# A change to a kernel

A Trainium2 kernel in Tile. Each change is traced through the code before it is run; then its result is given, and at the end why.

## The inputs

From the reference program:

~~~python
D_MODEL = 1024
BATCH = 1
SEQ = 512
DEPTH = 2
SSM_GROUP = 16
N_GROUPS = D_MODEL // SSM_GROUP
SSM_STATE = 64
N_HEADS = 16
HEAD_DIM = D_MODEL // N_HEADS
ATTN_DIM = N_HEADS * HEAD_DIM
D_FF = 4 * D_MODEL
Q_BLOCK = 128
N_A_LAYERS = DEPTH // 2
N_B_LAYERS = DEPTH - N_A_LAYERS
RMS_EPS = 1e-6
DT_MIN = 1e-3
DT_MAX = 1e-1
kernel_name = "s5_fox_yoco_hybrid_trunk"
_drawn_inputs = setup_inputs
def setup_inputs(seed: int = 0) -> dict:
    key = jax.random.key(seed)
    ks = jax.random.split(key, 20)
    f32 = jnp.float32
    def nrm(k, shape, scale):
        return scale * jax.random.normal(k, shape, f32)
    x = nrm(ks[0], (BATCH, SEQ, D_MODEL), 1.0)
    mix_norm = 1.0 + nrm(ks[1], (DEPTH, D_MODEL), 0.05)
    mlp_norm = 1.0 + nrm(ks[2], (DEPTH, D_MODEL), 0.05)
    mlp_w1 = nrm(ks[3], (DEPTH, D_MODEL, D_FF), D_MODEL ** -0.5)
    mlp_w2 = nrm(ks[4], (DEPTH, D_FF, D_MODEL), 0.5 * D_FF ** -0.5)
    ssm_log_dt = jax.random.uniform(ks[5], (N_A_LAYERS, N_GROUPS), f32,
                                    math.log(DT_MIN), math.log(DT_MAX))
    ssm_a_re = -0.5 + nrm(ks[6], (N_A_LAYERS, N_GROUPS, SSM_STATE), 0.01)
    ssm_a_im = math.pi * jnp.arange(SSM_STATE, dtype=f32) + nrm(ks[7], (N_A_LAYERS, N_GROUPS, SSM_STATE), 0.01)
    ssm_b_re = nrm(ks[8], (N_A_LAYERS, N_GROUPS, SSM_STATE, SSM_GROUP), (2 * SSM_GROUP) ** -0.5)
    ssm_b_im = nrm(ks[9], (N_A_LAYERS, N_GROUPS, SSM_STATE, SSM_GROUP), (2 * SSM_GROUP) ** -0.5)
    ssm_c_re = nrm(ks[10], (N_A_LAYERS, N_GROUPS, SSM_GROUP, SSM_STATE), (2 * SSM_STATE) ** -0.5)
    ssm_c_im = nrm(ks[11], (N_A_LAYERS, N_GROUPS, SSM_GROUP, SSM_STATE), (2 * SSM_STATE) ** -0.5)
    ssm_d = nrm(ks[12], (N_A_LAYERS, D_MODEL), 1.0)
    ssm_w_glu = nrm(ks[13], (N_A_LAYERS, D_MODEL, 2 * D_MODEL), D_MODEL ** -0.5)
    kv_norm = 1.0 + nrm(ks[14], (D_MODEL,), 0.05)
    w_kvf = nrm(ks[15], (D_MODEL, 2 * ATTN_DIM + N_HEADS), D_MODEL ** -0.5)
    b_f = jax.random.uniform(ks[16], (N_HEADS,), f32, 0.5, 3.0)
    attn_wq = nrm(ks[17], (N_B_LAYERS, D_MODEL, ATTN_DIM), D_MODEL ** -0.5)
    attn_wo = nrm(ks[18], (N_B_LAYERS, ATTN_DIM, D_MODEL), ATTN_DIM ** -0.5)
    final_norm = 1.0 + nrm(ks[19], (D_MODEL,), 0.05)
    return {"x": x, "mix_norm": mix_norm, "mlp_norm": mlp_norm, "mlp_w1": mlp_w1, "mlp_w2": mlp_w2,
            "ssm_log_dt": ssm_log_dt, "ssm_a_re": ssm_a_re, "ssm_a_im": ssm_a_im,
            "ssm_b_re": ssm_b_re, "ssm_b_im": ssm_b_im, "ssm_c_re": ssm_c_re, "ssm_c_im": ssm_c_im,
            "ssm_d": ssm_d, "ssm_w_glu": ssm_w_glu, "kv_norm": kv_norm, "w_kvf": w_kvf, "b_f": b_f,
            "attn_wq": attn_wq, "attn_wo": attn_wo, "final_norm": final_norm}
def setup_inputs(seed=0):
    import zlib
    import numpy as np
    out = dict(_drawn_inputs(seed))
    spreads = {}
    factors = {'ssm_a_re': 8.0,
     'ssm_b_re': 3.267,
     'ssm_b_im': 3.243,
     'ssm_c_re': 3.226,
     'ssm_c_im': 3.295}
    for name, (base, spread) in spreads.items():
        noise = np.random.default_rng([zlib.crc32(name.encode()), seed]).standard_normal(out[name].shape)
        drawn = base * np.exp(spread * noise) if base else spread * noise
        out[name] = __import__('jax').numpy.asarray(drawn.astype(out[name].dtype))
    for name, factor in factors.items():
        out[name] = (out[name] * factor).astype(out[name].dtype)
    return out
~~~

## The kernel

This version passes the check below. Parts that the changes do not touch are left out, as marked.

~~~python
import math
from contextlib import ExitStack
import concourse.bass as bass
import concourse.tile as tile
from concourse import mybir
from concourse.masks import make_identity
F32 = mybir.dt.float32
F32R = mybir.dt.float32r
I32 = mybir.dt.int32
AF = mybir.ActivationFunctionType
ALU = mybir.AluOpType
AX = mybir.AxisListType
PSUM = bass.MemoryType.PSUM
P = 128
SEQ = 512
D = 1024
KT = D // P
FF = 4096
NG = 64
GC = 16
NS = 64
T = 8
NCH = SEQ // T
GB = 8
NB = NG // GB
NH = 16
HD = 64
EPS = 1e-6
MAGIC = 12582912.0
TWO_PI = 2.0 * math.pi
UPTO = None
def body(tc, x, mix_norm, mlp_norm, mlp_w1, mlp_w2, log_dt, a_re, a_im, b_re, b_im,
         c_re, c_im, ssm_d, w_glu, kv_norm, w_kvf, b_f, wq, wo, final_norm, out):
    nc = tc.nc
    V, S, G, TE, DMA = nc.vector, nc.scalar, nc.gpsimd, nc.tensor, nc.sync
    with ExitStack() as ctx:
        cp = ctx.enter_context(tc.tile_pool(name="cp", bufs=1))
        ap_ = ctx.enter_context(tc.tile_pool(name="ap", bufs=9))
        stp = ctx.enter_context(tc.tile_pool(name="stp", bufs=3))
        wqp = ctx.enter_context(tc.tile_pool(name="wqp", bufs=4))
        ps = ctx.enter_context(tc.tile_pool(name="ps", bufs=8, space=PSUM))
        def act_t(name):
            return ap_.tile([P, 2, SEQ], F32R, name=name, tag="act")
        def pst(name):
            return ps.tile([P, 512], F32, name=name, tag="ps")
        ident = cp.tile([P, P], F32, name="ident")
        make_identity(nc, ident)
        ones = cp.tile([P, P], F32, name="ones")
        G.memset(ones, 1.0)
        gl = cp.tile([4 * KT, P], F32, name="gl")
        def rsqrt_mean(pool, ss, n, shape, tagp):
            a = pool.tile(shape, F32, name=tagp + "a", tag=tagp + "a")
            V.tensor_scalar(a, ss, 1.0 / n, EPS, ALU.mult, ALU.add)
            ah = pool.tile(shape, F32, name=tagp + "ah", tag=tagp + "ah")
            V.tensor_scalar(ah, a, -0.5, None, ALU.mult)
            y = pool.tile(shape, F32, name=tagp + "y", tag=tagp + "y")
            yi = y.bitcast(I32)
            V.tensor_scalar(yi, a.bitcast(I32), 1, None, ALU.logical_shift_right)
            V.tensor_scalar(yi, yi, -1.0, float(0x5F3759DF), ALU.mult, ALU.add)
            u = pool.tile(shape, F32, name=tagp + "u", tag=tagp + "u")
            for _ in range(4):
                V.tensor_tensor(u, y, y, op=ALU.mult)
                V.tensor_tensor(u, u, ah, op=ALU.mult)
                V.scalar_tensor_tensor(y, u, 1.5, y, op0=ALU.add, op1=ALU.mult)
            return y
        with ExitStack() as s5c:
            sp = s5c.enter_context(tc.tile_pool(name="sp", bufs=1))
            bp = s5c.enter_context(tc.tile_pool(name="bp", bufs=2))
            dp = s5c.enter_context(tc.tile_pool(name="dp", bufs=4, space=bass.MemoryType.DRAM))
            ldt = sp.tile([P, NG], F32, name="ldt")
            DMA.dma_start(ldt, log_dt[0].partition_broadcast(P))
            at = bp.tile([NG, 2, 2, NS], F32, name="at", tag="z", bufs=1)
# ... lines 73 to 75 left out
            def load_bc(sw):
                bc = wqp.tile([P, 2048], F32, name="bc", tag="wq")
                bcb = bc[0:64].rearrange("g (h e) -> g h e", h=2)
                bcc = bc[64:128].rearrange("g (c h p) -> g c h p", h=2, p=NS)
                for h in range(2):
                    b, c = ((b_re, c_re), (b_im, c_im))[(h + sw) % 2]
                    DMA.dma_start(bcb[:, h, :], b[0].rearrange("g p c -> g (p c)"))
                    DMA.dma_start(bcc[:, :, h, :], c[0])
                bcs.append((bcb, bcc))
            load_bc(0)
            xth = [wqp.tile([P, T // 2, 512], F32, name="xt", tag="wq") for _ in range(2)]
# ... lines 87 to 91 left out
            gbc = bp.tile([P, D], F32, name="gbc", tag="tB", bufs=2)
            DMA.dma_start(gbc, mix_norm[0].partition_broadcast(P))
            load_bc(1)
            def xt(t):
                return xth[t // 4][:, t % 4, :]
            dg = sp.tile([NG, 2, GC], F32, name="dg")
# ... lines 98 to 101 left out
            sg = sp.tile([P, 6], F32, name="sg")
# ... lines 103 to 108 left out
            V.memset(sg[:, 4:5], MAGIC)
            V.memset(sg[:, 3:4], 0.5 * math.pi)
            S.activation(sg[:, 5:6], sg[:, 0:1], AF.Sin)
            jt = sp.tile([P, T + 1], F32, name="jt")
            for m in range(T + 1):
                G.memset(jt[:, m:m + 1], float(m))
            dup = sp.tile([P, 64], F32, name="dup")
            G.tensor_copy(dup[0:64], ident[0:64, 0:64])
            G.tensor_copy(dup[64:128], ident[64:128, 64:128])
            ti = sp.tile([P, 1], I32, name="ti")
# ... lines 119 to 122 left out
            ab = sp.tile([P, 2, NG], F32, name="ab")
            S.activation(ab, pa[:, 0:128].rearrange("p (h g) -> p h g", h=2), AF.Copy)
            are, aim = ab[:, 0, :], ab[:, 1, :]
            def small(name):
                return sp.tile([P, NG], F32, name=name)
            def exp_acc(dst, src):
                n, r, q = small(dst.name + "n"), small(dst.name + "r"), small(dst.name + "q")
                V.tensor_scalar(n, src, 1.0 / math.log(2.0), MAGIC, ALU.mult, ALU.add)
                V.tensor_scalar(n, n, MAGIC, -126.0, ALU.subtract, ALU.max)
                V.tensor_scalar(n, n, 127.0, None, ALU.min)
                V.scalar_tensor_tensor(r, n, -0.693359375, src, op0=ALU.mult, op1=ALU.add)
                V.scalar_tensor_tensor(r, n, 2.12194440e-4, r, op0=ALU.mult, op1=ALU.add)
                V.tensor_scalar(q, r, 1.0 / 5040.0, None, ALU.mult)
                for f in (720.0, 120.0, 24.0, 6.0, 2.0, 1.0):
                    V.scalar_tensor_tensor(q, q, 1.0 / f, r, op0=ALU.add, op1=ALU.mult)
                V.tensor_scalar(n.bitcast(I32), n, 127.0, 8388608.0, ALU.add, ALU.mult)
                V.scalar_tensor_tensor(dst.t, q, 1.0, n, op0=ALU.add, op1=ALU.mult)
            class Dst:
                def __init__(self, name):
                    self.name, self.t = name, small(name)
            def bcast(ap, n):
                return ap.unsqueeze(2).broadcast_to([P, NG, n])
            def brow(ap):
                return ap.unsqueeze(1).broadcast_to([P, NG, ap.shape[-1]])
            def reduce(a, k):
                V.tensor_scalar(k, a, MAGIC, MAGIC, ALU.add, ALU.subtract)
                V.tensor_tensor(a, a, k, op=ALU.subtract)
            dt_ = Dst("dtt")
            exp_acc(dt_, ldt)
            dtt = dt_.t
            ard, th = small("ard"), small("th")
            V.tensor_tensor(th, aim, dtt, op=ALU.mult)
            G.tensor_tensor(ard, are, dtt, op=ALU.mult)
# ... lines 156 to 162 left out
            tmp = [bp.tile([P, 2, NG, T], F32, name="tmp", tag=tg, bufs=nb)
# ... lines 164 to 174 left out
            tA = [sp.tile([P, NG, T], F32, name=f"tA{i}") for i in range(2)]
            rr = Dst("rr")
            exp_acc(rr, ard)
            V.reciprocal(RN[:, :, 0], rr.t)
            G.tensor_copy(RP[:, :, 0], rr.t)
# ... lines 180 to 183 left out
            tk = bp.tile([P, NG, T], F32, name="tk", tag="P2", bufs=2)
            for i, f in ((0, f8), (1, f64)):
                G.tensor_tensor(tA[i], bcast(f, T), brow(jt[:, 0:T]), op=ALU.mult)
                G.tensor_scalar(tk, tA[i], MAGIC, MAGIC, ALU.add, ALU.subtract)
                G.tensor_tensor(tA[i], tA[i], tk, op=ALU.subtract)
            r8 = small("r8")
            G.tensor_copy(r8, RP[:, :, T - 1])
            den, cr, ci, t1 = small("den"), small("cr"), small("ci"), small("t1")
            wr, wi, t2 = small("wr"), small("wi"), small("t2")
# ... lines 193 to 196 left out
            V.tensor_tensor(wr, rr.t, CM[:, :, 0], op=ALU.mult)
            V.tensor_scalar(wr, wr, 1.0, None, ALU.subtract)
            V.tensor_tensor(wi, rr.t, SM[:, :, 0], op=ALU.mult)
# ... lines 200 to 207 left out
            ML = sp.tile([P, 4, NG, T], F32, name="ML")
# ... lines 209 to 214 left out
            V.tensor_tensor(M2, MI, bcast(cr, T), op=ALU.mult)
            V.tensor_tensor(kk, MR, bcast(ci, T), op=ALU.mult)
            V.tensor_tensor(M2, M2, kk, op=ALU.add)
            V.tensor_scalar(M2, M2, sg[:, 0:1], None, ALU.mult)
            V.scalar_tensor_tensor(L1, RP, sg[:, 1:2], CM, op0=ALU.mult, op1=ALU.mult)
            V.scalar_tensor_tensor(L2, RP, -1.0, SM, op0=ALU.mult, op1=ALU.mult)
            XY = sp.tile([P, 4, NG, GC], F32, name="XY")
            gview = gbc.rearrange("p (g c) -> p g c", c=GC)
            for sw in range(2):
                for half in range(2):
                    px = pst("px")
                    for c8 in range(8):
                        c = half * 8 + c8
                        src = bcs[sw][0].rearrange("g h (p c) -> g (h p) c", c=GC)[:, :, c]
                        TE.transpose(px[:, c8 * 64:(c8 + 1) * 64], src, ident[0:64, 0:64])
                    V.tensor_tensor(XY[:, sw, :, half * 8:half * 8 + 8].rearrange("p g c -> p c g"),
                                    px.rearrange("p (c g) -> p c g", g=NG),
                                    gview[:, :, half * 8:half * 8 + 8].rearrange("p g c -> p c g"),
                                    op=ALU.mult)
                for half in range(2):
                    px = pst("px")
                    for c8 in range(8):
                        c = half * 8 + c8
                        TE.transpose(px[:, c8 * 64:(c8 + 1) * 64], bcs[sw][1][:, c], ident[64:128, 64:128])
                    S.activation(XY[:, 2 + sw, :, half * 8:half * 8 + 8].rearrange("p g c -> p c g"),
                                 px.rearrange("p (c g) -> p c g", g=NG), AF.Copy)
            W = {}
            def bm(m, b):
                return m[:, b * GB:(b + 1) * GB, :].unsqueeze(2).broadcast_to([P, GB, GC, T])
            def bx(n, b):
                return XY[:, n, b * GB:(b + 1) * GB, :].unsqueeze(3).broadcast_to([P, GB, GC, T])
            SRC = {"Win": (M1, M2, 0), "Wout": (L1, L2, 2)}
            def a_mul(nm_, b, part):
                m1, m2_, n = SRC[nm_]
                if part == 0:
                    if nm_ == "Win":
                        W[nm_, b] = bp.tile([P, GB, GC, T], F32, name="Win", tag="Win", bufs=3)
                    else:
                        W["TW", b] = wqp.tile([P, 2, GB, GC, T], F32, name="TW", tag="wq")
                        W[nm_, b] = W["TW", b][:, 0]
                    V.tensor_tensor(W[nm_, b], bm(m1, b), bx(n, b), op=ALU.mult)
                else:
                    W["tB", nm_] = bp.tile([P, GB, GC, T], F32, name="tB", tag="tB", bufs=2)
                    V.tensor_tensor(W["tB", nm_], bm(m2_, b), bx(n + 1, b), op=ALU.mult)
            def a_add(nm_, b):
                G.tensor_tensor(W[nm_, b], W[nm_, b], W["tB", nm_], op=ALU.add)
            CS = {}
            def fl(ap):
                return ap.rearrange("p g j -> p (g j)")
            def tables(q):
                gs = slice(q * GB, (q + 1) * GB)
                cs_t = ap_.tile([P, 2, GB, NCH], F32, name="cs", tag="act")
                CS[q] = cs_t
                an = bp.tile([P, GB, T, T], F32, name="an", tag="an", bufs=1)
                kn = bp.tile([P, GB, T, T], F32, name="kn", tag="kn", bufs=1)
                G.tensor_tensor(an, tA[1][:, gs, :].unsqueeze(3).broadcast_to([P, GB, T, T]),
                                tA[0][:, gs, :].unsqueeze(2).broadcast_to([P, GB, T, T]), op=ALU.add)
                af, kf = an.rearrange("p g a b -> p (g a b)"), kn.rearrange("p g a b -> p (g a b)")
                S.activation(kf, af, AF.Identity, bias=sg[:, 4:5])
                V.scalar_tensor_tensor(af, kf, MAGIC, af, op0=ALU.subtract, op1=ALU.subtract)
                S.activation(fl(cs_t[:, 1]), af, AF.Sin, scale=sg[:, 2:3])
                S.activation(kf, af, AF.Abs)
                S.activation(fl(cs_t[:, 0]), kf, AF.Sin, scale=-TWO_PI, bias=sg[:, 3:4])
            with tc.high_priority():
                ss = sp.tile([P, T], F32, name="ss")
                junk = bp.tile([P, 512], F32, name="junk", tag="P3", bufs=2)
                for t in range(T):
                    S.activation(junk, xt(t), AF.Square, accum_out=ss[:, t:t + 1])
                pn = pst("pn")
                for h in range(2):
                    TE.matmul(pn[h * 64:(h + 1) * 64, 0:T], dup, ss, start=True, stop=True)
                rx = rsqrt_mean(sp, pn[:, 0:T], float(D), [P, T], "rx")
                xsh = [ap_.tile([P, GB, GC, T], F32, name="xs", tag="act") for _ in range(4)]
                for q in range(4):
                    for t in range(T):
                        src = xt(t)[:, q * P:q * P + P].rearrange("p (g c) -> p g c", c=GC)
                        if t % 2:
                            S.activation(xsh[q][:, :, :, t], src, AF.Copy, scale=rx[:, t:t + 1])
                        else:
                            G.tensor_scalar(xsh[q][:, :, :, t], src, rx[:, t:t + 1], None, ALU.mult)
            tf = sp.tile([P, 1], F32, name="tf")
            V.tensor_scalar(ti, ti, T - 1, None, ALU.bitwise_and)
            V.tensor_copy(tf, ti)
            mask = sp.tile([P, GC, T], F32, name="mask")
            V.tensor_scalar(mask, jt[:, 0:T].unsqueeze(1).broadcast_to([P, GC, T]), tf, None, ALU.is_ge)
            drep = sp.tile([NG, GC, T], F32, name="drep")
# ... lines 301 to 306 left out
            Uall = sp.tile([P, NG, NCH], F32, name="Uall")
            def make_u(b):
                hs = slice((b // 4) * 64, (b // 4) * 64 + 64)
                pu = pst("pu")
                for g in range(GB):
                    TE.transpose(pu[:, g * 64:(g + 1) * 64], xsh[b % 4][hs, g], ident[hs, hs])
                S.activation(Uall[:, b * GB:(b + 1) * GB, :], pu.rearrange("p (g j) -> p g j", g=GB), AF.Copy)
            def g2(name, bufs=1):
                return bp.tile([P, GB, NCH], F32, name=name, tag=name, bufs=bufs)
            WT, TP, DD, DS, DEC, PP, YU, YZ = {}, {}, {}, {}, {}, {}, {}, {}
            Z = []
            def b_pw(b):
                WT[b] = bp.tile([P, GB, P], F32, name="WinT", tag="WinT", bufs=2)
                for hf in range(2):
                    pw = pst("pw")
                    for g4 in range(4):
                        TE.transpose(pw[:, g4 * P:(g4 + 1) * P], W["Win", b][:, hf * 4 + g4], ident)
                    S.activation(WT[b][:, hf * 4:hf * 4 + 4, :], pw.rearrange("p (g c) -> p g c", g=4), AF.Copy)
            def b_pt(b):
                TP[b] = [pst("pt") for _ in range(2)]
                for g in range(GB):
                    TE.matmul(TP[b][g // 4][:, (g % 4) * P:(g % 4 + 1) * P], W["Win", b][:, g], W["Wout", b][:, g],
                              start=True, stop=True)
            def b_toep(b):
                Toep = W["TW", b][:, 1].rearrange("p g c t -> p g (c t)")
                for hf in range(2):
                    V.tensor_tensor(Toep[:, hf * 4:hf * 4 + 4, :], TP[b][hf].rearrange("p (g c) -> p g c", g=4),
                                    mask.rearrange("p c t -> p (c t)").unsqueeze(1).broadcast_to([P, 4, P]),
                                    op=ALU.mult)
                TP[b] = Toep
            def swap(dst, src):
                DMA.dma_start(dst[0:64], src[64:128])
                DMA.dma_start(dst[64:128], src[0:64])
            def c_dec(b):
                DEC[b] = g2("dec")
                S.activation(DEC[b], r8[:, b * GB:(b + 1) * GB].unsqueeze(2).broadcast_to([P, GB, NCH]), AF.Copy)
                G.memset(DEC[b][:, :, NCH - 1:NCH], 0.0)
            def c_pd(b):
                pd = pst("pd")
                for g in range(GB):
                    TE.matmul(pd[:, g * 64:(g + 1) * 64], WT[b][:, g], Uall[:, b * GB + g, :],
                              start=True, stop=True)
                DD[b], DS[b] = g2("dd", 2), g2("ds", 2)
                S.activation(fl(DD[b]), pd, AF.Copy)
                swap(DS[b], DD[b])
            def c_cos(b):
                G.tensor_tensor(DD[b], DD[b], CS[b][:, 0], op=ALU.mult)
            def c_scan(b):
                V.tensor_tensor(DS[b], DS[b], CS[b][:, 1], op=ALU.mult)
                V.tensor_tensor(DD[b], DD[b], DS[b], op=ALU.add)
                tz = bp.tile([P, GB * NCH + 1], F32, name="tz", tag="tz", bufs=1)
                V.memset(tz[:, 0:1], 0.0)
                V.tensor_tensor_scan(tz[:, 1:GB * NCH + 1], fl(DD[b]), fl(DEC[b]), 0.0, op0=ALU.add, op1=ALU.mult)
                tzs = tz[:, 0:GB * NCH].rearrange("p (g j) -> p g j", g=GB)
                P1, P2, P3 = g2("P1", 2), g2("P2", 2), g2("P3", 2)
                V.tensor_tensor(P2, tzs, CS[b][:, 1], op=ALU.mult)
                swap(P3, P2)
                G.tensor_tensor(P1, tzs, CS[b][:, 0], op=ALU.mult)
                PP[b] = (P1, P3)
            def c_padd(b):
                G.tensor_tensor(PP[b][0], PP[b][0], PP[b][1], op=ALU.add)
            def d_ud(b):
                gs = slice(b * GB, (b + 1) * GB)
                YU[b] = g2("UD", 2)
                G.tensor_tensor(YU[b], Uall[:, gs, :], Dk[:, gs].unsqueeze(2).broadcast_to([P, GB, NCH]),
                                op=ALU.mult)
            def d_py(b):
                py = pst("py")
                for g in range(GB):
                    cs = slice(g * 64, (g + 1) * 64)
                    TE.matmul(py[:, cs], TP[b][:, g], Uall[:, b * GB + g, :], start=True, stop=False)
                    TE.matmul(py[:, cs], W["Wout", b][:, g], PP[b][0][:, g, :], start=False, stop=True)
                YZ[b] = py
            def d_yv(b):
                V.tensor_tensor(YU[b], YZ[b].rearrange("p (g j) -> p g j", g=GB), YU[b], op=ALU.add)
                yz = bp.tile([P, T, NCH], F32, name="yz", tag="yz", bufs=2)
                scr = dp.tile([GB, P, NCH], F32, name="scr", tag="scr")
                DMA.dma_start(scr.rearrange("g q j -> q g j"), YU[b])
                DMA.dma_start(yz, scr.rearrange("g (c t) j -> (g c) t j", t=T))
                YZ[b] = yz
            def e_gelu(b):
                z = bp.tile([P, SEQ], F32, name="z", tag="z", bufs=1)
                S.activation(z.rearrange("p (j t) -> p t j", t=T), YZ[b], AF.Gelu_apprx_tanh)
                zt = act_t("zt")
                Z.append(zt)
                S.activation(zt[:, 0], z, AF.Copy)
                V.tensor_tensor(zt[:, 1], z, zt[:, 0].bitcast(F32), op=ALU.subtract)
            def on(fn, b, *a):
                if 0 <= b < NB:
                    fn(*(a[:1] + (b,) + a[1:]) if a else (b,))
            for b in range(2):
                a_mul("Win", b, 0)
                a_mul("Win", b, 1)
                a_add("Win", b)
                a_mul("Wout", b, 0)
                a_mul("Wout", b, 1)
                a_add("Wout", b)
                if b == 0:
                    make_u(0)
                    b_pw(0)
                    b_pt(0)
                    b_toep(0)
                    c_dec(0)
            make_u(4)
            for b in range(NB):
                tables(b)
                if b not in (0, 4):
                    make_u(b)
            ENG = {mybir.EngineType.PE, mybir.EngineType.DVE, mybir.EngineType.Activation, mybir.EngineType.Pool}
            with tc.manual_schedule(engines=ENG):
                for n in range(NB + 2):
                    on(c_pd, n)
                    on(c_padd, n - 1)
                    on(d_ud, n)
                    on(c_cos, n)
                    on(b_pw, n + 1)
                    on(a_mul, n + 2, "Win", 0)
                    on(a_mul, n + 2, "Win", 1)
                    on(a_add, n + 2, "Win")
                    on(b_pt, n + 1)
                    on(d_py, n - 1)
                    on(a_mul, n + 2, "Wout", 0)
                    on(a_mul, n + 2, "Wout", 1)
                    on(a_add, n + 2, "Wout")
                    on(c_scan, n)
                    on(b_toep, n + 1)
                    on(d_yv, n - 1)
                    on(c_dec, n + 1)
                    on(e_gelu, n - 2)
        pg = pst("pg")
        TE.transpose(pg[:, 0:4 * KT], gl, ident[0:4 * KT, 0:4 * KT])
        gains = cp.tile([P, 4, KT], F32, name="gains")
        V.tensor_copy(gains, pg[:, 0:4 * KT].rearrange("p (i k) -> p i k", i=4))
        def dump(tiles):
            for k in range(KT):
                zz = stp.tile([P, SEQ], F32, name="zz", tag="zz")
                V.tensor_copy(zz, tiles[k])
                DMA.dma_start(out[0].rearrange("t (k p) -> k p t", p=P)[k], zz)
        if UPTO == "z":
            for k in range(KT):
                zz = stp.tile([P, SEQ], F32, name="zz", tag="zz")
# ... lines 448 to 450 left out
        hp = ctx.enter_context(tc.tile_pool(name="hp", bufs=1))
        m2 = ctx.enter_context(tc.tile_pool(name="m2", bufs=2))
        kvp = ctx.enter_context(tc.tile_pool(name="kvp", bufs=1))
        def act2_t(name):
            return m2.tile([P, 2, SEQ], F32R, name=name, tag="act2", bufs=8)
        def tmp_t(name, bufs=4):
            return m2.tile([P, SEQ], F32, name=name, tag="tmp", bufs=bufs)
        def wchunk(w, r0, c0):
            st = stp.tile([P, 4, 256], F32, name="st", tag="st")
            DMA.dma_start(st, w[r0:r0 + 512, c0:c0 + 256].rearrange("(k p) n -> p k n", p=P))
            wt = wqp.tile([P, 2, 4, 256], F32R, name="wt", tag="wq")
            S.activation(wt[:, 0], st, AF.Copy)
            V.tensor_tensor(wt[:, 1], st, wt[:, 0].bitcast(F32), op=ALU.subtract)
            return wt
        PASSES = ((0, 0), (0, 1), (1, 0))
        def gemm_pair(w, r0, c0, acts, pts):
            for _ in gemm_pieces(w, r0, c0, acts, pts):
                pass
        def gemm_pieces(w, r0, c0, acts, pts):
            for kh in range(2):
                wt = wchunk(w, r0 + kh * 512, c0)
                for m in range(2):
                    yield
                    n = 0
                    for k in range(4):
                        for a, b in PASSES:
                            TE.matmul(pts[m], wt[:, a, k, m * P:(m + 1) * P], acts[kh * 4 + k][:, b],
                                      start=(kh == 0 and n == 0), stop=(kh == 1 and n == 11))
                            n += 1
        def split_act(dst, src):
            S.activation(dst[:, 0], src, AF.Copy)
            V.tensor_tensor(dst[:, 1], src, dst[:, 0].bitcast(F32), op=ALU.subtract)
        def split_gain(dst, k, gi):
            g = gains[:, gi, k:k + 1]
            S.activation(dst[:, 0], hT[:, k, :], AF.Copy, scale=g)
            V.scalar_tensor_tensor(dst[:, 1], hT[:, k, :], g, dst[:, 0].bitcast(F32),
                                   op0=ALU.mult, op1=ALU.subtract)
        class Norm:
            def __init__(self):
                self.ss = None
            def add(self, k):
                sq = tmp_t("sq")
                S.activation(sq, hT[:, k, :], AF.Square)
                if self.ss is None:
                    self.ss = m2.tile([P, SEQ], F32, name="ssum", tag="ssum", bufs=1)
                    G.tensor_copy(self.ss, sq)
                else:
                    G.tensor_tensor(self.ss, self.ss, sq, op=ALU.add)
            def finish(self, bc=True):
# ... lines 500 to 511 left out
                rbc = m2.tile([P, SEQ], F32, name="rbc", tag="rbc", bufs=1)
                S.activation(rbc, pb, AF.Copy)
                return rv, rbc
        hT = hp.tile([P, KT, SEQ], F32, name="hT")
        for h in range(2):
            xr = []
            for i in range(2):
                xr.append(m2.tile([P, 2, 512], F32, name="xr", tag="pT", bufs=2))
# ... lines 520 to 526 left out
        H = []
# ... lines 528 to 547 left out
        def mlp(layer, H, rbc, after):
            for q in range(4):
                A = []
# ... lines 551 to 570 left out
        HK, HQ = [], []
        nm = Norm()
        def after0(m):
            nm.add(m)
            h = act2_t("hk")
            split_gain(h, m, 1)
            HK.append(h)
# ... lines 578 to 586 left out
        wf = m2.tile([P, KT, NH], F32, name="wf", tag="tmp", bufs=4)
        DMA.dma_start(wf, w_kvf[:, 2 * D:2 * D + NH].rearrange("(k p) n -> p k n", p=P))
        wfp = wqp.tile([P, 2, KT, P], F32R, name="wfp", tag="wq")
# ... lines 590 to 594 left out
        bft = m2.tile([P, 1], F32, name="bft", bufs=1)
# ... lines 596 to 605 left out
        V.tensor_tensor(fx, pf, rbc, op=ALU.mult)
# ... lines 607 to 612 left out
        V.tensor_tensor(fa, fx, fa, op=ALU.add)
# ... lines 614 to 616 left out
        NF = kvp.tile([P, SEQ], F32R, name="NF")
# ... lines 618 to 620 left out
        sel = kvp.tile([P, NH], F32R, name="sel")
# ... lines 622 to 624 left out
        identr = kvp.tile([P, P], F32R, name="identr")
        V.tensor_copy(identr, ident)
        mneg = m2.tile([P, P], F32, name="mneg", tag="tmp", bufs=4)
        G.memset(mneg, 0.0)
        G.affine_select(mneg, mneg, pattern=[[-1, P]], compare_op=ALU.is_ge, fill=-float(2 ** 100),
                        base=0, channel_multiplier=1)
        mneg_r = kvp.tile([P, P], F32R, name="mneg_r")
        V.tensor_copy(mneg_r, mneg)
        VT, KTt, QT, OT = {}, {}, {}, []
        def v_chunk(cc):
            VT[cc] = kvp.tile([P, 4, 4, 2, HD], F32R, name="vt", tag="vt", bufs=2)
# ... lines 636 to 650 left out
        def k_chunk(cc):
            pk = [pst("pk") for _ in range(2)]
            yield from gemm_pieces(w_kvf, 0, cc * 256, HK, pk)
            for j in range(2):
                t = tmp_t("kq")
                V.tensor_tensor(t, pk[j], rbc, op=ALU.mult)
                KTt[cc * 2 + j] = act_t("kt")
                split_act(KTt[cc * 2 + j], t)
        def q_chunk(cc):
            pk = [pst("pk") for _ in range(2)]
            yield from gemm_pieces(wq[0], 0, cc * 256, HQ, pk)
            for j in range(2):
                t = tmp_t("kq")
                V.scalar_tensor_tensor(t, pk[j], HD ** -0.5, rbc, op0=ALU.mult, op1=ALU.mult)
                QT[cc * 2 + j] = kvp.tile([P, 2, SEQ], F32R, name="qt", tag="qt", bufs=8)
                split_act(QT[cc * 2 + j], t)
        def run(*gens):
            for g in gens:
                for _ in g:
                    pass
        def st_s(hd, i):
# ... lines 672 to 682 left out
            mx = m2.tile([P, 3], F32, name="mx", tag="mx", bufs=6)
            V.tensor_reduce(mx[:, 0:1], psx[:, 0:n], AX.X, ALU.max, negate=True)
            pb_ = m2.tile([P, SEQ], F32, name="prob", tag="prob", bufs=3)
# ... lines 686 to 689 left out
        def st_t(pb_, i):
            n = P * (i + 1)
            ptp = pst("ptp")
            for kt in range(i + 1):
                TE.transpose(ptp[:, kt * P:(kt + 1) * P], pb_[:, kt * P:(kt + 1) * P], ident)
            pT = m2.tile([P, 2, SEQ], F32R, name="pT", tag="pT", bufs=2)
            S.activation(pT[:, 0, 0:n], ptp[:, 0:n], AF.Copy)
            V.tensor_tensor(pT[:, 1, 0:n], ptp[:, 0:n], pT[:, 0, 0:n].bitcast(F32), op=ALU.subtract)
            return pT
# ... lines 699 to 721 left out
        def fillers():
            for cc in range(1, 4):
                for g in (v_chunk(cc), k_chunk(cc)):
                    for _ in g:
                        yield cc
# ... lines 727 to 744 left out
        H = []
# ... lines 746 to 761 left out
        gf = kvp.tile([P, D], F32, name="gf", tag="qt", bufs=8)
        DMA.dma_start(gf, final_norm.partition_broadcast(P))
        mlp(1, H, rbc, nm.add)
        rv, _ = nm.finish(False)
# ... lines 766 to 774 left out
_INS = ["x", "mix_norm", "mlp_norm", "mlp_w1", "mlp_w2", "ssm_log_dt", "ssm_a_re", "ssm_a_im",
        "ssm_b_re", "ssm_b_im", "ssm_c_re", "ssm_c_im", "ssm_d", "ssm_w_glu", "kv_norm", "w_kvf",
        "b_f", "attn_wq", "attn_wo", "final_norm"]
_OUTS = [((1, SEQ, D), "float32")]
def kernel(**inputs):
# ... lines 780 to 786 left out
    for name in _INS:
        a = _np.ascontiguousarray(inputs[name])
        arrays[f"in_{name}_dram"] = a
        args.append(nc.dram_tensor(f"in_{name}_dram", a.shape, _mybir.dt.from_np(a.dtype),
                                   kind="ExternalInput").ap())
    for i, (shape, dtype) in enumerate(_OUTS):
        dt = _mybir.dt.from_np(_np.dtype(dtype))
        args.append(nc.dram_tensor(f"out_{i}_dram", shape, dt, kind="ExternalOutput").ap())
# ... lines 795 to 799 left out
~~~

## The check

Each version is built for the chip and then run in the instruction-level simulator with its race detector on. The run must end, and the outputs must be finite and agree with the reference within bounds. A version can fail by a data race, a semaphore race, a deadlock, NaN or inf, wrong values, a read of memory that it has not written, or a refusal by the build. The simulator fills memory that was never written with NaN and refuses most reads of bytes that still belong to an earlier tile. Tile gives a tile its slot at its first write; tiles of one tag take their slots in the order in which the code first writes them, while other ready work may be reordered; a deadlock over slots is found when the kernel is built.

## Change 1, to the kernel above

~~~diff
--- before.py
+++ after.py
@@ -99,6 +99,8 @@
             DMA.dma_start(dg[:, 1, :], mix_norm[0].rearrange("(g c) -> g c", c=GC))
             for i, gsrc in enumerate((mlp_norm[0], kv_norm, mix_norm[1], mlp_norm[1])):
                 DMA.dma_start(gl[i * KT:(i + 1) * KT, :], gsrc.rearrange("(k p) -> k p", p=P))
+            ENG = {mybir.EngineType.PE, mybir.EngineType.DVE, mybir.EngineType.Activation, mybir.EngineType.Pool}
+            s5c.enter_context(tc.manual_schedule(engines=ENG))
             sg = sp.tile([P, 6], F32, name="sg")
             V.memset(sg[0:64, 0:1], -1.0)
             V.memset(sg[64:128, 0:1], 1.0)
@@ -106,8 +108,8 @@
             V.memset(sg[64:128, 1:2], -1.0)
             V.memset(sg[0:64, 2:3], -TWO_PI)
             V.memset(sg[64:128, 2:3], TWO_PI)
+            V.memset(sg[:, 3:4], 0.5 * math.pi)
             V.memset(sg[:, 4:5], MAGIC)
-            V.memset(sg[:, 3:4], 0.5 * math.pi)
             S.activation(sg[:, 5:6], sg[:, 0:1], AF.Sin)
             jt = sp.tile([P, T + 1], F32, name="jt")
             for m in range(T + 1):
@@ -125,8 +127,8 @@
             are, aim = ab[:, 0, :], ab[:, 1, :]
             def small(name):
                 return sp.tile([P, NG], F32, name=name)
-            def exp_acc(dst, src):
-                n, r, q = small(dst.name + "n"), small(dst.name + "r"), small(dst.name + "q")
+            def exp_acc(dst, src, tagp):
+                n, r, q = small(tagp + "n"), small(tagp + "r"), small(tagp + "q")
                 V.tensor_scalar(n, src, 1.0 / math.log(2.0), MAGIC, ALU.mult, ALU.add)
                 V.tensor_scalar(n, n, MAGIC, -126.0, ALU.subtract, ALU.max)
                 V.tensor_scalar(n, n, 127.0, None, ALU.min)
@@ -136,10 +138,7 @@
                 for f in (720.0, 120.0, 24.0, 6.0, 2.0, 1.0):
                     V.scalar_tensor_tensor(q, q, 1.0 / f, r, op0=ALU.add, op1=ALU.mult)
                 V.tensor_scalar(n.bitcast(I32), n, 127.0, 8388608.0, ALU.add, ALU.mult)
-                V.scalar_tensor_tensor(dst.t, q, 1.0, n, op0=ALU.add, op1=ALU.mult)
-            class Dst:
-                def __init__(self, name):
-                    self.name, self.t = name, small(name)
+                V.scalar_tensor_tensor(dst, q, 1.0, n, op0=ALU.add, op1=ALU.mult)
             def bcast(ap, n):
                 return ap.unsqueeze(2).broadcast_to([P, NG, n])
             def brow(ap):
@@ -147,12 +146,13 @@
             def reduce(a, k):
                 V.tensor_scalar(k, a, MAGIC, MAGIC, ALU.add, ALU.subtract)
                 V.tensor_tensor(a, a, k, op=ALU.subtract)
-            dt_ = Dst("dtt")
-            exp_acc(dt_, ldt)
-            dtt = dt_.t
+            def fl(ap):
+                return ap.rearrange("p g j -> p (g j)")
+            dtt = small("dtt")
+            exp_acc(dtt, ldt, "ed")
             ard, th = small("ard"), small("th")
+            G.tensor_tensor(ard, are, dtt, op=ALU.mult)
             V.tensor_tensor(th, aim, dtt, op=ALU.mult)
-            G.tensor_tensor(ard, are, dtt, op=ALU.mult)
             k1, f1 = small("k1"), small("f1")
             V.tensor_scalar(k1, th, 1.0 / TWO_PI, MAGIC, ALU.mult, ALU.add)
             V.tensor_scalar(k1, k1, MAGIC, None, ALU.subtract)
@@ -173,30 +173,58 @@
             V.tensor_scalar(f64, f8, 8.0, None, ALU.mult)
             reduce(f64, k1)
             tA = [sp.tile([P, NG, T], F32, name=f"tA{i}") for i in range(2)]
-            rr = Dst("rr")
-            exp_acc(rr, ard)
-            V.reciprocal(RN[:, :, 0], rr.t)
-            G.tensor_copy(RP[:, :, 0], rr.t)
+            tks = [bp.tile([P, NG, T], F32, name="tk", tag="P2", bufs=2) for i in range(2)]
+            for i, f in ((0, f8), (1, f64)):
+                G.tensor_tensor(tA[i], bcast(f, T), brow(jt[:, 0:T]), op=ALU.mult)
+            XY = sp.tile([P, 4, NG, GC], F32, name="XY")
+            gview = gbc.rearrange("p (g c) -> p g c", c=GC)
+            def xy_b(sw, half):
+                px = pst("px")
+                for c8 in range(8):
+                    c = half * 8 + c8
+                    src = bcs[sw][0].rearrange("g h (p c) -> g (h p) c", c=GC)[:, :, c]
+                    TE.transpose(px[:, c8 * 64:(c8 + 1) * 64], src, ident[0:64, 0:64])
+                return px
+            def xy_b2(sw, half, px):
+                V.tensor_tensor(XY[:, sw, :, half * 8:half * 8 + 8].rearrange("p g c -> p c g"),
+                                px.rearrange("p (c g) -> p c g", g=NG),
+                                gview[:, :, half * 8:half * 8 + 8].rearrange("p g c -> p c g"), op=ALU.mult)
+            def xy_c(sw, half):
+                px = pst("px")
+                for c8 in range(8):
+                    c = half * 8 + c8
+                    TE.transpose(px[:, c8 * 64:(c8 + 1) * 64], bcs[sw][1][:, c], ident[64:128, 64:128])
+                S.activation(XY[:, 2 + sw, :, half * 8:half * 8 + 8].rearrange("p g c -> p c g"),
+                             px.rearrange("p (c g) -> p c g", g=NG), AF.Copy)
+            pxb = [xy_b(0, 0), xy_b(0, 1)]
+            xy_c(0, 0)
+            xy_c(0, 1)
+            ss = sp.tile([P, T], F32, name="ss")
+            junk = bp.tile([P, 512], F32, name="junk", tag="P3", bufs=2)
+            for t in range(T):
+                S.activation(junk, xt(t), AF.Square, accum_out=ss[:, t:t + 1])
+            pn = pst("pn")
+            for h in range(2):
+                TE.matmul(pn[h * 64:(h + 1) * 64, 0:T], dup, ss, start=True, stop=True)
+            den, cr, ci, t1 = small("den"), small("cr"), small("ci"), small("t1")
+            wr, wi, t2 = small("wr"), small("wi"), small("t2")
+            rr = small("rr")
+            exp_acc(rr, ard, "er")
+            V.reciprocal(RN[:, :, 0], rr)
+            V.tensor_copy(RP[:, :, 0], rr)
             for R in (RN, RP):
                 V.tensor_tensor(R[:, :, 1], R[:, :, 0], R[:, :, 0], op=ALU.mult)
                 V.tensor_tensor(R[:, :, 2:4], R[:, :, 0:2], bcast(R[:, :, 1], 2), op=ALU.mult)
                 V.tensor_tensor(R[:, :, 4:8], R[:, :, 0:4], bcast(R[:, :, 3], 4), op=ALU.mult)
-            tk = bp.tile([P, NG, T], F32, name="tk", tag="P2", bufs=2)
-            for i, f in ((0, f8), (1, f64)):
-                G.tensor_tensor(tA[i], bcast(f, T), brow(jt[:, 0:T]), op=ALU.mult)
-                G.tensor_scalar(tk, tA[i], MAGIC, MAGIC, ALU.add, ALU.subtract)
-                G.tensor_tensor(tA[i], tA[i], tk, op=ALU.subtract)
             r8 = small("r8")
             G.tensor_copy(r8, RP[:, :, T - 1])
-            den, cr, ci, t1 = small("den"), small("cr"), small("ci"), small("t1")
-            wr, wi, t2 = small("wr"), small("wi"), small("t2")
             V.tensor_tensor(den, are, are, op=ALU.mult)
             V.tensor_tensor(t1, aim, aim, op=ALU.mult)
             V.tensor_tensor(den, den, t1, op=ALU.add)
             V.reciprocal(den, den)
-            V.tensor_tensor(wr, rr.t, CM[:, :, 0], op=ALU.mult)
+            V.tensor_tensor(wr, rr, CM[:, :, 0], op=ALU.mult)
             V.tensor_scalar(wr, wr, 1.0, None, ALU.subtract)
-            V.tensor_tensor(wi, rr.t, SM[:, :, 0], op=ALU.mult)
+            V.tensor_tensor(wi, rr, SM[:, :, 0], op=ALU.mult)
             V.tensor_tensor(cr, wr, are, op=ALU.mult)
             V.tensor_tensor(t1, wi, aim, op=ALU.mult)
             V.tensor_tensor(ci, wi, are, op=ALU.mult)
@@ -212,32 +240,8 @@
             V.tensor_tensor(M1, MR, bcast(cr, T), op=ALU.mult)
             V.tensor_tensor(kk, MI, bcast(ci, T), op=ALU.mult)
             V.tensor_tensor(M1, M1, kk, op=ALU.subtract)
-            V.tensor_tensor(M2, MI, bcast(cr, T), op=ALU.mult)
-            V.tensor_tensor(kk, MR, bcast(ci, T), op=ALU.mult)
-            V.tensor_tensor(M2, M2, kk, op=ALU.add)
-            V.tensor_scalar(M2, M2, sg[:, 0:1], None, ALU.mult)
-            V.scalar_tensor_tensor(L1, RP, sg[:, 1:2], CM, op0=ALU.mult, op1=ALU.mult)
-            V.scalar_tensor_tensor(L2, RP, -1.0, SM, op0=ALU.mult, op1=ALU.mult)
-            XY = sp.tile([P, 4, NG, GC], F32, name="XY")
-            gview = gbc.rearrange("p (g c) -> p g c", c=GC)
-            for sw in range(2):
-                for half in range(2):
-                    px = pst("px")
-                    for c8 in range(8):
-                        c = half * 8 + c8
-                        src = bcs[sw][0].rearrange("g h (p c) -> g (h p) c", c=GC)[:, :, c]
-                        TE.transpose(px[:, c8 * 64:(c8 + 1) * 64], src, ident[0:64, 0:64])
-                    V.tensor_tensor(XY[:, sw, :, half * 8:half * 8 + 8].rearrange("p g c -> p c g"),
-                                    px.rearrange("p (c g) -> p c g", g=NG),
-                                    gview[:, :, half * 8:half * 8 + 8].rearrange("p g c -> p c g"),
-                                    op=ALU.mult)
-                for half in range(2):
-                    px = pst("px")
-                    for c8 in range(8):
-                        c = half * 8 + c8
-                        TE.transpose(px[:, c8 * 64:(c8 + 1) * 64], bcs[sw][1][:, c], ident[64:128, 64:128])
-                    S.activation(XY[:, 2 + sw, :, half * 8:half * 8 + 8].rearrange("p g c -> p c g"),
-                                 px.rearrange("p (c g) -> p c g", g=NG), AF.Copy)
+            xy_b2(0, 0, pxb[0])
+            xy_b2(0, 1, pxb[1])
             W = {}
             def bm(m, b):
                 return m[:, b * GB:(b + 1) * GB, :].unsqueeze(2).broadcast_to([P, GB, GC, T])
@@ -259,39 +263,69 @@
             def a_add(nm_, b):
                 G.tensor_tensor(W[nm_, b], W[nm_, b], W["tB", nm_], op=ALU.add)
             CS = {}
-            def fl(ap):
-                return ap.rearrange("p g j -> p (g j)")
-            def tables(q):
+            def tab1(q):
                 gs = slice(q * GB, (q + 1) * GB)
-                cs_t = ap_.tile([P, 2, GB, NCH], F32, name="cs", tag="act")
-                CS[q] = cs_t
-                an = bp.tile([P, GB, T, T], F32, name="an", tag="an", bufs=1)
-                kn = bp.tile([P, GB, T, T], F32, name="kn", tag="kn", bufs=1)
+                an = bp.tile([P, GB, T, T], F32, name="an", tag="an", bufs=2)
+                kn = bp.tile([P, GB, T, T], F32, name="kn", tag="kn", bufs=2)
                 G.tensor_tensor(an, tA[1][:, gs, :].unsqueeze(3).broadcast_to([P, GB, T, T]),
                                 tA[0][:, gs, :].unsqueeze(2).broadcast_to([P, GB, T, T]), op=ALU.add)
                 af, kf = an.rearrange("p g a b -> p (g a b)"), kn.rearrange("p g a b -> p (g a b)")
                 S.activation(kf, af, AF.Identity, bias=sg[:, 4:5])
+                CS[q] = (af, kf)
+            def tab2(q):
+                af, kf = CS[q]
                 V.scalar_tensor_tensor(af, kf, MAGIC, af, op0=ALU.subtract, op1=ALU.subtract)
+            def tab3(q):
+                af, kf = CS[q]
+                cs_t = ap_.tile([P, 2, GB, NCH], F32, name="cs", tag="act")
                 S.activation(fl(cs_t[:, 1]), af, AF.Sin, scale=sg[:, 2:3])
                 S.activation(kf, af, AF.Abs)
                 S.activation(fl(cs_t[:, 0]), kf, AF.Sin, scale=-TWO_PI, bias=sg[:, 3:4])
-            with tc.high_priority():
-                ss = sp.tile([P, T], F32, name="ss")
-                junk = bp.tile([P, 512], F32, name="junk", tag="P3", bufs=2)
+                CS[q] = cs_t
+            rx = rsqrt_mean(sp, pn[:, 0:T], float(D), [P, T], "rx")
+            xsh = [wqp.tile([P, NG // 4, GC, T], F32, name="xs", tag="wq") for _ in range(2)]
+            def make_xs(q):
                 for t in range(T):
-                    S.activation(junk, xt(t), AF.Square, accum_out=ss[:, t:t + 1])
-                pn = pst("pn")
-                for h in range(2):
-                    TE.matmul(pn[h * 64:(h + 1) * 64, 0:T], dup, ss, start=True, stop=True)
-                rx = rsqrt_mean(sp, pn[:, 0:T], float(D), [P, T], "rx")
-                xsh = [ap_.tile([P, GB, GC, T], F32, name="xs", tag="act") for _ in range(4)]
-                for q in range(4):
-                    for t in range(T):
-                        src = xt(t)[:, q * P:q * P + P].rearrange("p (g c) -> p g c", c=GC)
-                        if t % 2:
-                            S.activation(xsh[q][:, :, :, t], src, AF.Copy, scale=rx[:, t:t + 1])
-                        else:
-                            G.tensor_scalar(xsh[q][:, :, :, t], src, rx[:, t:t + 1], None, ALU.mult)
+                    src = xt(t)[:, q * 256:q * 256 + 256].rearrange("p (g c) -> p g c", c=GC)
+                    if t % 2:
+                        S.activation(xsh[q][:, :, :, t], src, AF.Copy, scale=rx[:, t:t + 1])
+                    else:
+                        V.tensor_scalar(xsh[q][:, :, :, t], src, rx[:, t:t + 1], None, ALU.mult)
+            Uall = sp.tile([P, NG, NCH], F32, name="Uall")
+            def make_u(b):
+                hs = slice((b // 4) * 64, (b // 4) * 64 + 64)
+                pu = pst("pu")
+                for g in range(GB):
+                    gg = (b % 4) * GB + g
+                    TE.transpose(pu[:, g * 64:(g + 1) * 64], xsh[gg // 16][hs, gg % 16], ident[hs, hs])
+                S.activation(Uall[:, b * GB:(b + 1) * GB, :], pu.rearrange("p (g j) -> p g j", g=GB), AF.Copy)
+            for i in range(2):
+                V.tensor_scalar(tks[i], tA[i], MAGIC, MAGIC, ALU.add, ALU.subtract)
+                G.tensor_tensor(tA[i], tA[i], tks[i], op=ALU.subtract)
+            make_xs(0)
+            V.tensor_tensor(M2, MI, bcast(cr, T), op=ALU.mult)
+            V.tensor_tensor(kk, MR, bcast(ci, T), op=ALU.mult)
+            V.tensor_tensor(M2, M2, kk, op=ALU.add)
+            V.tensor_scalar(M2, M2, sg[:, 0:1], None, ALU.mult)
+            V.scalar_tensor_tensor(L1, RP, sg[:, 1:2], CM, op0=ALU.mult, op1=ALU.mult)
+            V.scalar_tensor_tensor(L2, RP, -1.0, SM, op0=ALU.mult, op1=ALU.mult)
+            pxb = [xy_b(1, 0), xy_b(1, 1)]
+            xy_c(1, 0)
+            xy_c(1, 1)
+            make_u(0)
+            make_u(1)
+            a_mul("Win", 0, 0)
+            a_mul("Wout", 0, 0)
+            xy_b2(1, 0, pxb[0])
+            xy_b2(1, 1, pxb[1])
+            a_mul("Win", 0, 1)
+            a_mul("Wout", 0, 1)
+            a_add("Win", 0)
+            a_add("Wout", 0)
+            make_xs(1)
+            tab1(0)
+            tab2(0)
+            tab3(0)
             tf = sp.tile([P, 1], F32, name="tf")
             V.tensor_scalar(ti, ti, T - 1, None, ALU.bitwise_and)
             V.tensor_copy(tf, ti)
@@ -304,13 +338,6 @@
             TE.transpose(pk[:, 0:64], drep, ident[0:64, 0:64])
             Dk = small("Dk")
             V.tensor_copy(Dk, pk[:, 0:64])
-            Uall = sp.tile([P, NG, NCH], F32, name="Uall")
-            def make_u(b):
-                hs = slice((b // 4) * 64, (b // 4) * 64 + 64)
-                pu = pst("pu")
-                for g in range(GB):
-                    TE.transpose(pu[:, g * 64:(g + 1) * 64], xsh[b % 4][hs, g], ident[hs, hs])
-                S.activation(Uall[:, b * GB:(b + 1) * GB, :], pu.rearrange("p (g j) -> p g j", g=GB), AF.Copy)
             def g2(name, bufs=1):
                 return bp.tile([P, GB, NCH], F32, name=name, tag=name, bufs=bufs)
             WT, TP, DD, DS, DEC, PP, YU, YZ = {}, {}, {}, {}, {}, {}, {}, {}
@@ -394,45 +421,45 @@
             def on(fn, b, *a):
                 if 0 <= b < NB:
                     fn(*(a[:1] + (b,) + a[1:]) if a else (b,))
-            for b in range(2):
-                a_mul("Win", b, 0)
-                a_mul("Win", b, 1)
-                a_add("Win", b)
-                a_mul("Wout", b, 0)
-                a_mul("Wout", b, 1)
-                a_add("Wout", b)
-                if b == 0:
-                    make_u(0)
-                    b_pw(0)
-                    b_pt(0)
-                    b_toep(0)
-                    c_dec(0)
-            make_u(4)
-            for b in range(NB):
-                tables(b)
-                if b not in (0, 4):
-                    make_u(b)
-            ENG = {mybir.EngineType.PE, mybir.EngineType.DVE, mybir.EngineType.Activation, mybir.EngineType.Pool}
-            with tc.manual_schedule(engines=ENG):
-                for n in range(NB + 2):
-                    on(c_pd, n)
-                    on(c_padd, n - 1)
-                    on(d_ud, n)
-                    on(c_cos, n)
-                    on(b_pw, n + 1)
-                    on(a_mul, n + 2, "Win", 0)
-                    on(a_mul, n + 2, "Win", 1)
-                    on(a_add, n + 2, "Win")
-                    on(b_pt, n + 1)
-                    on(d_py, n - 1)
-                    on(a_mul, n + 2, "Wout", 0)
-                    on(a_mul, n + 2, "Wout", 1)
-                    on(a_add, n + 2, "Wout")
-                    on(c_scan, n)
-                    on(b_toep, n + 1)
-                    on(d_yv, n - 1)
-                    on(c_dec, n + 1)
-                    on(e_gelu, n - 2)
+            b_pw(0)
+            b_pt(0)
+            a_mul("Win", 1, 0)
+            a_mul("Win", 1, 1)
+            a_add("Win", 1)
+            b_toep(0)
+            a_mul("Wout", 1, 0)
+            a_mul("Wout", 1, 1)
+            a_add("Wout", 1)
+            c_dec(0)
+            tab1(1)
+            tab2(1)
+            for b in range(2, NB):
+                make_u(b)
+            tab3(1)
+            for n in range(NB + 2):
+                on(c_pd, n)
+                on(c_padd, n - 1)
+                on(d_ud, n)
+                on(c_cos, n)
+                on(b_pw, n + 1)
+                on(a_mul, n + 2, "Win", 0)
+                on(a_mul, n + 2, "Win", 1)
+                on(a_add, n + 2, "Win")
+                on(b_pt, n + 1)
+                on(d_py, n - 1)
+                on(a_mul, n + 2, "Wout", 0)
+                on(a_mul, n + 2, "Wout", 1)
+                on(a_add, n + 2, "Wout")
+                on(c_scan, n)
+                on(b_toep, n + 1)
+                on(d_yv, n - 1)
+                on(c_dec, n + 1)
+                if n < 2:
+                    for q in range(2 + 3 * n, 5 + 3 * n):
+                        tab1(q)
+                        tab2(q)
+                        tab3(q)
+                on(e_gelu, n - 2)
         pg = pst("pg")
         TE.transpose(pg[:, 0:4 * KT], gl, ident[0:4 * KT, 0:4 * KT])
         gains = cp.tile([P, 4, KT], F32, name="gains")
~~~

### Trace

1. The hunks in the diff's order.
 - `ENG` and `s5c.enter_context(tc.manual_schedule(engines=ENG))` move up to before `sg`, so PE, DVE, Activation and Pool follow code order through the whole S5 section.
 - The two `sg` memsets of columns 3 and 4 swap.
 - `exp_acc` takes a tile and `tagp`; `Dst` goes; `fl` moves up; `ard` and `th` swap.
 - `tks` makes two tiles of tag `P2`. `XY` is split into `xy_b`, `xy_b2` and `xy_c` (tag `ps`). `ss`, `junk` and `pn` move up.
 - The first `RP` column is copied by V instead of G. `tk` rounding moves later and to V.
 - `M2`, `L1` and `L2` move below `make_xs(0)`.
 - `tables` becomes `tab1`, `tab2` and `tab3`; `an` and `kn` get `bufs=2`.
 - `xsh` changes from four `act` tiles to two `wq` tiles, `[P, 16, GC, T]`. `make_u` is re-indexed and the prologue is written out by hand.
 - In the main loop, tables 2 to 7 are built in trips n = 0 and 1.

2. `exp_acc` renaming. `small(tagp + "n")` with "ed" and "er" gives distinct names. `dst` is now the tile: `exp_acc(dtt, ldt, "ed")`, `exp_acc(rr, ard, "er")`. All later uses read `rr`, not `rr.t`. The `sg` columns are disjoint, and both are written before `tab1` and `tab3` read them. Closed.

3. `fl` is now defined before `tab3`, `c_pd` and `c_scan`. It is the same function. `ss` and `dup` are written before the `pn` matmul, and the two `pn` halves use partitions 0–63 and 64–127. Closed.

4. `tks`: `tA[i]` is first the product; V then writes `tks[i] = round(tA[i])`, and G subtracts it from `tA[i]`. Both tiles are 64·8·4 = 2048 bytes, the size of `g2("P2")`. `tab1(0)` comes after both subtractions. V writing an SBUF tile that G reads is a dependency between engines that Tile tracks. Values are unchanged.

5. PSUM. Tag `ps` has 8 slots of one bank. Up to `pn` the code takes `pa`, two `px` in `pxb`, two in `xy_c` and `pn`: six. The first `pxb` pair is held until `xy_b2(0, …)` on V, and PE does not need those banks earlier. The second `pxb` brings the count to eight, and `xy_c(1, …)` reuses `pa` or an `xy_c(0, …)` bank, whose readers are already ahead in the Activation order. No cycle here.

6. `xs` indexing. `make_xs(q)` copies columns `q * 256:q * 256 + 256` of each `xt(t)`, 16 groups of 16. `make_u(b)` uses `gg = (b % 4) * GB + g` and `xsh[gg // 16][hs, gg % 16]`. For b = 0, `gg` = 0..7 in `xsh[0]`; b = 1 gives 8..15 in `xsh[0]`; b = 2 and 3 use `xsh[1]`; b = 4 and 5 use `xsh[0]` again on partitions 64–127; b = 6 and 7 use `xsh[1]`. The element mapping is right. It also fixes the lifetime: `xsh[0]` lives until `make_u(5)`.

7. Space. `an` and `kn` each gain 8·8·8·4 = 2048 bytes, 4096 in all. Printed tiles:
 - `cp`: 512·3 + 128 = 1664.
 - `ap_`: 9·4096 = 36864.
 - `stp`: 3·4096 = 12288.
 - `wqp`: 4·8192 = 32768.
 - `bp`, with `Win` 12288, `tB` 8192, `an` and `kn` 8192, `WinT` 8192, `dec` 2048, six double `g2` tags 24576, `tz` 2080, `yz` 4096, `z` 2048: 71712.
 - `sp`, with `XY` 16384, `Uall` 16384, `ML` 8192, `tA` 4096, about 23 small tiles 5888 and the rest about 2496: about 53440.

 The sum is about 208736 against about 212992 bytes usable by the Trainium skill's SBUF page (224 KiB less 16 KiB). About 4 KiB is left for tiles in omitted lines, so nothing printed overflows.

8. Slots of tag `wq`, `bufs=4`. Is there always a slot for each new tile? First writes in code order are `bc` (load_bc(0)), `xt` 0, `xt` 1, `bc` (load_bc(1)): slots 0, 1, 2 and 3 are all taken. The next is `xsh[0]` in `make_xs(0)`. It needs a release; `bc` 0 was last read by `xy_b(0, …)` and `xy_c(0, 0)`, `xy_c(0, 1)`, all earlier in PE order. `xsh[0]` takes slot 0.

9. The next first write of the tag is in `a_mul("Wout", 0, 0)`: `W["TW", b] = wqp.tile([P, 2, GB, GC, T], F32, name="TW", tag="wq")`, then V writes `W[nm_, b]`. `bc` 1 was last read by `xy_b(1, 0)`, `xy_b(1, 1)`, `xy_c(1, 0)` and `xy_c(1, 1)`, all before it. `TW` 0 takes slot 3.

10. The next is `xsh[1]` in `make_xs(1)`. Its first instruction is the t = 0 one, `V.tensor_scalar(xsh[q][:, :, :, t], src, rx[:, t:t + 1], None, ALU.mult)`. The four holders at that point:
 - Slot 0, `xsh[0]`: still to be read by `make_u(4)` and `make_u(5)`, which run in `for b in range(2, NB): make_u(b)`, further down.
 - Slot 1, `xt` 0: read by this very `make_xs(1)`, t = 0..3, columns 256 to 511.
 - Slot 2, `xt` 1: read by this `make_xs(1)`, t = 4..7.
 - Slot 3, `TW` 0: read by `b_pt(0)`, written by `b_toep(0)`, and read by `d_py(0)` at n = 1.

 All four are live.

11. Could any of them be released without `xsh[1]` being written? `xt` 0 and `xt` 1 need the reads that write `xsh[1]` itself. `TW` 0 needs `d_py(0)` at n = 1; before it in PE order comes `make_u(2)`, which reads `xsh[1]`. `xsh[0]` needs `make_u(5)`; before it on PE come `make_u(2)` and `make_u(3)`, which read `xsh[1]`. V also holds `b_toep(0)` behind the blocked instruction. Every release waits for the blocked write, so this is a cycle. Reordering is no way out for the `xt` tiles, since the write and the read are one instruction; and with `manual_schedule` covering PE and V, `make_u(4)` and `make_u(5)` cannot be hoisted.

12. Was this cycle absent before? Before, `xs` used `ap_` tag `act` with 9 slots (4 `xs` plus `cs`), and in S5 the `wq` tag met only `bc`, `xt` and `TW`, so `xt` was released without a new `wq` slot. The change puts `xs` into the full tag. Could an omitted line alter the count? Lines 87 to 91 sit next to the `xt` tiles and cannot reduce it: the two `bc`, two `xt`, two `xs` and `TW` tiles are all printed. The depth `bufs=4` is printed too.

13. Remaining places. The `act` tag now holds only `cs` tiles in S5 before the `zt` tiles, 9 slots: `cs` 0 to 7 and the first `zt` fit, and `cs` 0 is released after `c_scan(0)`. `an` and `kn` at `bufs=2` rotate with readers in order. Neither fails first.

14. Weighing. The space sum is tight but fits on printed tiles. The cycle on tag `wq` at `make_xs(1)` holds on every schedule: five live tiles (`xt` 0, `xt` 1, `xsh[0]`, `TW` 0, `xsh[1]`) for four slots. The forecast is that the build finds a deadlock over slots.

Verdict before the run: it deadlocks (chance of passing: 3 in 100).

### Result

The version deadlocked.

~~~text
DeadlockException: Deadlock detected!
Tile st_1487 (needed by I-1488, InstDMACopy from kernel.py::487) is waiting for a slot of tag 'st' (without tag= or offset=, a tile's tag is its name) of pool 'stp' (bufs=3); all of that tag's slots are held by st_1398, st_1427, st_1458.
Tile xs_330 (needed by I-421, InstActivation from kernel.py::291) is waiting for a slot of tag 'wq' of pool 'wqp' (bufs=4); all of that tag's slots are held by TW_410, xs_329, xt_96, xt_97.
If the tiles on a line above must be live at the same time, raise bufs= for their tag or give some of them another tag.
  line 822, in kernel: with _tile.TileContext(nc, schedule_with_timeline_sim=True) as tc:
~~~

## Trying a fix

Steps 10 and 11 found this fault: `xs_330` is `xsh[1]`, and `TW_410`, `xs_329`, `xt_96` and `xt_97` are their four holders of tag `wq`, `bufs=4`. The `st_1487` line concerns later weight loads, likely stalled behind it. The repair returns `xs` to four 4096-byte tiles of tag `act`.

~~~diff
--- before.py
+++ after.py
@@ -284,12 +284,13 @@
                 CS[q] = cs_t
             rx = rsqrt_mean(sp, pn[:, 0:T], float(D), [P, T], "rx")
-            xsh = [wqp.tile([P, NG // 4, GC, T], F32, name="xs", tag="wq") for _ in range(2)]
-            def make_xs(q):
-                for t in range(T):
-                    src = xt(t)[:, q * 256:q * 256 + 256].rearrange("p (g c) -> p g c", c=GC)
-                    if t % 2:
-                        S.activation(xsh[q][:, :, :, t], src, AF.Copy, scale=rx[:, t:t + 1])
-                    else:
-                        V.tensor_scalar(xsh[q][:, :, :, t], src, rx[:, t:t + 1], None, ALU.mult)
+            xsh = [ap_.tile([P, GB, GC, T], F32, name="xs", tag="act") for _ in range(4)]
+            def make_xs(h):
+                for q in (2 * h, 2 * h + 1):
+                    for t in range(T):
+                        src = xt(t)[:, q * P:q * P + P].rearrange("p (g c) -> p g c", c=GC)
+                        if t % 2:
+                            S.activation(xsh[q][:, :, :, t], src, AF.Copy, scale=rx[:, t:t + 1])
+                        else:
+                            V.tensor_scalar(xsh[q][:, :, :, t], src, rx[:, t:t + 1], None, ALU.mult)
             Uall = sp.tile([P, NG, NCH], F32, name="Uall")
             def make_u(b):
@@ -297,6 +298,5 @@
                 pu = pst("pu")
                 for g in range(GB):
-                    gg = (b % 4) * GB + g
-                    TE.transpose(pu[:, g * 64:(g + 1) * 64], xsh[gg // 16][hs, gg % 16], ident[hs, hs])
+                    TE.transpose(pu[:, g * 64:(g + 1) * 64], xsh[b % 4][hs, g], ident[hs, hs])
                 S.activation(Uall[:, b * GB:(b + 1) * GB, :], pu.rearrange("p (g j) -> p g j", g=GB), AF.Copy)
             for i in range(2):
~~~

Tag `act` has nine slots: four `xs` and `cs` 0 make five, all `xs` are last read by `make_u(7)` before `tab3(1)`, and later at most eight `cs` are live before the first `zt`. In `wq`, `TW` 0 and 1 follow the two `bc`, and `TW` 2 and 3 the two `xt`. Pool sizes do not change. The remaining risk is a second cycle under the wider manual order, or one through left-out tiles, that this fault hid. Chance of passing: 82 in 100.

The patched version passed the check.

The run confirms that moving `xs` out of tag `wq` removes the cycle, and no second one showed; the `st` wait went with it. The patch cures the fault, which arises in the build; the patched version was run only in the simulator, not on a chip. It gives up one part of the change, the two 16-group `xs` tiles, so the copies number 32 instead of 16. The wide `manual_schedule`, the split tables and the rounding on V stay.

## Why change 1 failed

The deciding rule is that a tile gets its slot at its first write, and that tiles of one tag are first written in code order, as stated with the check. At the first write of `xsh[1]` all four slots are held, and each holder is still used by an instruction that writes `xsh[1]` itself or that waits for it through the data or the fixed engine order.

In the original passing kernel `xs` had tag `act` with 9 slots, so the release of `xt` never waited on a new `wq` slot.

On a chip. The build stops while the instructions are being ordered, so no program exists and nothing reaches a chip.

The trace in hindsight. Steps 8 to 11 decided it, and their count of live tiles against four slots holds. Step 10 takes the t = 0 write on V as first in code order; the message names an InstActivation, which fits an odd t of the same `make_xs(1)`. Step 7's space total left omitted lines open; the patched version keeps every pool's slot sizes and builds, so that doubt is settled, as is step 13's on `an` and `kn`. Step 13's count for `act` was for `cs` and `zt` alone; with four `xs` added the nine slots still sufficed. Step 12 judged that the left-out lines 87 to 91 could not lower the count, and the holder list bears it out.

To carry over. When a tile moves to another tag, list that tag's first writes in code order. Wherever all slots are held, check that all uses of some holder can finish without waiting for the new write.
